# A change to a kernel

A Trainium2 kernel in raw Bass for eight cores. Each change is traced through the code before it is run; then its result is given, and at the end why.

## The inputs

From the reference program:

~~~python
D_MODEL = 1024
BATCH = 2
SEQ = 8192
DEPTH = 1
HEAD_DIM = 64
GRID_W = 64
NA_HEADS = 8
NA_KH_MAX = 8
NA_KW = 16
NA_QCB = NA_KW
NA_SPAN = 2 * NA_KW
SW_HEADS = 8
SW_KV_HEADS = 2
SW_WINDOW = 128
SW_BLOCK = 128
T5_BUCKETS = 32
T5_MAX_DIST = 128
FFN_HIDDEN = -(-8 * D_MODEL // (3 * 256)) * 256
A_W = NA_HEADS * HEAD_DIM
B_QW = SW_HEADS * HEAD_DIM
B_KVW = SW_KV_HEADS * HEAD_DIM
IN_WIDTHS = [A_W, A_W, A_W, B_QW, B_KVW, B_KVW, D_MODEL, D_MODEL]
IN_WIDTH = sum(IN_WIDTHS)
IN_SPLITS = list(np.cumsum(IN_WIDTHS)[:-1])
RMS_EPS = 1e-6
NEG_INF = -1e30
def setup_inputs(seed: int = 0) -> dict:
    key = jax.random.key(seed)
    ks = jax.random.split(key, 18)
    f32 = jnp.float32
    def w(k, shape, fan_in):
        return jax.random.normal(k, shape, f32) * fan_in ** -0.5
    def gain(k, shape):
        return 1.0 + 0.05 * jax.random.normal(k, shape, f32)
    return {
        "x": jax.random.normal(ks[0], (BATCH, SEQ, D_MODEL), f32),
        "norm_mix": gain(ks[1], (DEPTH, D_MODEL)),
        "w_in": w(ks[2], (DEPTH, D_MODEL, IN_WIDTH), D_MODEL),
        "q_norm_a": gain(ks[3], (DEPTH, HEAD_DIM)),
        "k_norm_a": gain(ks[4], (DEPTH, HEAD_DIM)),
        "rpb_a": 0.1 * jax.random.normal(ks[5], (DEPTH, 2 * NA_KH_MAX - 1, 2 * NA_KW - 1, NA_HEADS), f32),
        "q_norm_b": gain(ks[6], (DEPTH, HEAD_DIM)),
        "k_norm_b": gain(ks[7], (DEPTH, HEAD_DIM)),
        "sink_b": 1.0 + 0.5 * jax.random.normal(ks[8], (DEPTH, SW_HEADS), f32),
        "t5_table": 0.1 * jax.random.normal(ks[9], (T5_BUCKETS, SW_HEADS), f32),
        "w_branch_a": w(ks[10], (DEPTH, A_W, D_MODEL), A_W),
        "w_branch_b": w(ks[11], (DEPTH, B_QW, D_MODEL), B_QW),
        "w_out": w(ks[12], (DEPTH, D_MODEL, D_MODEL), D_MODEL),
        "norm_ffn": gain(ks[13], (DEPTH, D_MODEL)),
        "w_gate": w(ks[14], (DEPTH, D_MODEL, FFN_HIDDEN), D_MODEL),
        "w_up": w(ks[15], (DEPTH, D_MODEL, FFN_HIDDEN), D_MODEL),
        "w_down": w(ks[16], (DEPTH, FFN_HIDDEN, D_MODEL), FFN_HIDDEN),
    }
~~~

## The kernel

This version passes the check below. Parts that the changes do not touch are left out, as marked.

~~~python
import numpy as np
import concourse.bass as bass
import concourse.mybir as mybir
from concourse.bass_utils import run_bass_kernel_spmd
F32 = mybir.dt.float32
BF16 = mybir.dt.bfloat16
AF = mybir.ActivationFunctionType
ALU = mybir.AluOpType
AX = mybir.AxisListType
NCORES = 8
D = 1024
T = 8192
TOK = 2048
NT = 16
NE = 20
# ... lines 16 to 20 left out
MYBASE = 17920
SB_TOP = 229376
TOTAL = SB_TOP - MYBASE
_TILE_ORDER = np.arange(128).reshape(2, 8, 8).transpose(1, 0, 2).reshape(128)
def _t5_bucket(rel):
    half = 16
# ... lines 27 to 33 left out
def _build_tabA(rpb, s):
# ... lines 35 to 40 left out
    for v, cb in enumerate([0, 1, 3]):
# ... lines 42 to 45 left out
        dc = np.clip(kc[:, None] - qc[None, :], -15, 15) + 15
        for i in range(5):
# ... lines 48 to 50 left out
            if (i == 3 and s == 0) or (i == 4 and s == 3):
                ok = np.ones((128, 64), dtype=bool)
            vals = rpb[np.clip(dr + 7, 0, 14), dc, :]
            vals = np.where((ok & colok)[:, :, None], vals, np.float32(NEG))
            for hh in range(2):
                out[:, v, hh, :, i, :] = np.transpose(vals[:, :, order[hh]], (0, 2, 1))
    return np.ascontiguousarray(out.reshape(128, 6 * HS))
def _build_tabB(t5):
    out = np.full((3, 128, 8, 128), NEG, dtype=np.float32)
    k = _TILE_ORDER[:, None]
    q = _TILE_ORDER[None, :]
    for jb in range(3):
        rel = (jb - 1) * 128 + k - q
        ok = np.abs(rel) <= 128
        vals = t5[_t5_bucket(rel), :]
        vals = np.where(ok[:, :, None], vals, np.float32(NEG))
        out[jb] = np.transpose(vals, (0, 2, 1))
    return np.ascontiguousarray(np.transpose(out, (1, 0, 2, 3)).reshape(128, 3 * 1024))
def build_program():
    nc = bass.Bass("TRN2", target_bir_lowering=False)
    PE, DVE, ACT, POOL, SP = nc.tensor, nc.vector, nc.scalar, nc.gpsimd, nc.sync
    def din(name, shape, dt=F32):
        return nc.dram_tensor(name, list(shape), dt, kind="ExternalInput").ap()
    xe = din("xe", [NE * 128, D])
    w_grp = {"vA": din("w_va", [128, 4096]), "kA": din("w_ka", [128, 4096]), "qA": din("w_qa", [128, 4096]),
# ... lines 76 to 87 stand in the diff
    w_y = din("w_y", [8, 128, 1024])
    w_out = din("w_out", [128, 8192])
    w_gu = din("w_gu", [NFC, 128, 2048])
    w_dn = din("w_dn", [NFC, 128, 1024])
# ... lines 92 to 94 left out
    def at(name, shape, dt, rel):
        nbytes = int(np.prod(shape[1:])) * (4 if dt == F32 else 2)
        assert rel % 32 == 0, (name, rel)
        assert rel + nbytes <= TOTAL, (name, rel, nbytes, TOTAL)
        return nc.alloc_sbuf_tensor_at(name, list(shape), dt, offset=MYBASE + rel)
# ... lines 100 to 103 left out
    VB = at("VB", [128, 18, 2, 65], BF16, 70144)
    tabBsb = at("tabBsb", [128, 3, 1024], BF16, 74848)
    ZA = 80992
# ... lines 107 to 129 stand in the diff
    grow = at("grow", [1, D], F32, Z1 + 20480)
# ... lines 131 to 137 stand in the diff
    ZS = ZQ + 16384
    sq = [at("sq%d" % i, [128, 16, 65], F32, ZS + 4160 * i) for i in range(2)]
    qn = [at("qn%d" % i, [128, 1024], BF16, ZS + 8320 + 2048 * i) for i in range(3)]
    TAIL = ZS + 16384
    ssq = [at("ssq%d" % i, [128, 16], F32, TAIL + 64 * i) for i in range(3)]
    rstd = [at("rstd%d" % i, [128, 16], F32, TAIL + 192 + 64 * i) for i in range(3)]
    identf = at("identf", [128, 128], F32, TAIL + 384)
    assert TAIL + 384 + 512 <= CB
    VA = [at("VA%d" % i, [128, 10, 520], BF16, Z1 + 10400 * i) for i in range(2)]
    PT = [at("PT%d" % i, [128, 4, 320], BF16, Z1 + 20800 + 2560 * i) for i in range(6)]
    PR = [at("PR%d" % i, [128, 768], BF16, Z1 + 36160 + 1536 * i) for i in range(3)]
    ot = [at("ot%d" % i, [128, 256], BF16, Z1 + 40768 + 512 * i) for i in range(2)]
    ZG = Z1 + 42080
    wgr = [at("wgr%d" % i, [128, 8, 128], BF16, ZG + 2048 * i) for i in range(4)]
    assert ZG + 8192 + 4096 <= ZQ
# ... lines 153 to 167 left out
    assert ZF + 12288 + 2048 <= ZG
# ... lines 169 to 179 left out
    sgb = [at("sgb%d" % i, [128, 512], F32, x) for i, x in enumerate([ZB + 16384, ZS + 10240])]
    x2t = [at("x2t%d" % i, [128, D], F32, ZX + 4096 * i) for i in range(2)]
    d_at = [ZF + 12288, ZQ + 8192] + [ZO + 2048 * i for i in range(8)] + [ZX + 8192 + 2048 * i for i in range(4)]
    d_at += [ZB + 2048 * i for i in range(6)] + [CB, CB + 2048]
    WD = [at("WD%d" % j, [128, D], BF16, d_at[j]) for j in range(NFC)]
    ps = nc.alloc_psum_tensor("ps", [128, 4096], F32)
    def bank(k, n=1):
        return ps[:, 512 * k:512 * (k + n)]
    def bankbf(k, n=1):
        return ps[:, 512 * k:512 * (k + n)].bitcast(BF16)
    def sem(name):
# ... lines 191 to 206 stand in the diff
    s_recA, s_nA, s_otA, s_oA = sem("recA"), sem("nA"), sem("otA"), sem("oA")
    s_wg = [sem("wg%d" % i) for i in range(4)]
    s_gmm, s_tanh, s_sig = sem("gmm"), sem("tanh"), sem("sig")
    s_gst = [sem("gst%d" % i) for i in range(3)]
    s_sB, s_expB, s_mulB, s_pvB = sem("sB"), sem("expB"), sem("mulB"), sem("pvB")
    s_denB, s_recB, s_nB, s_otB, s_oB = sem("denB"), sem("recB"), sem("nB"), sem("otB"), sem("oB")
    s_wy = [sem("wy%d" % i) for i in range(8)]
    s_wout = sem("wout")
    s_gl = [sem("gl%d" % i) for i in range(6)]
    s_xl2 = [sem("xl2_%d" % i) for i in range(4)]
    s_st2 = [sem("st2_%d" % i) for i in range(4)]
    s_ya, s_yb, s_t1, s_t2, s_yadd = sem("ya"), sem("yb"), sem("t1"), sem("t2"), sem("yadd")
    s_xmm, s_res, s_sq2, s_var2, s_rs2 = sem("xmm"), sem("res"), sem("sq2"), sem("var2"), sem("rs2")
    s_h2, s_h2tr, s_h2T = sem("h2"), sem("h2tr"), sem("h2T")
    s_wgu = [sem("wgu%d" % j) for j in range(11)]
    s_wd = [sem("wd%d" % j) for j in range(6)]
    s_gu, s_silu, s_u, s_dmm, s_fin = sem("gu"), sem("silu"), sem("u"), sem("dmm"), sem("fin")
    s_x2l = [sem("x2l%d" % i) for i in range(2)]
    s_ost = [sem("ost%d" % i) for i in range(2)]
    SPAN = [0, 8, 24, 32]
    CBS = (0, 3, 1, 2)
    VAR = [0, 1, 1, 2]
# ... lines 229 to 235 stand in the diff
        return hTh, (e if e < 2 else e - 16) * 128
# ... lines 237 to 245 stand in the diff
        return 10 * (j // 4) + 3 + 2 * (j % 4)
# ... lines 247 to 255 stand in the diff
        STEPS += [("X", x // 2, x % 2), ("Y", (10 + x) // 8, (10 + x) % 8)]
    STEPS += [("X", x // 2, x % 2) for x in range(22, 32)]
    H2_AT = {STEPS.index(("X", t, 1)) + 2: t for t in range(NT)}
    TR_AT = {STEPS.index(("X", t, 1)) + 4: t for t in range(NT)}
    def pe_program():
        def x_turn(e):
            if e == 0:
                PE.wait_ge(s_ident, 1)
            PE.wait_ge(s_hs, e + 1)
            if e > 0:
                PE.wait_ge(s_hT, e)
            pT = bankbf(0)
            for c in range(8):
                ins = PE.transpose(out=pT[:, c * 128:(c + 1) * 128], in_=hb[e % 4][:, c * 128:(c + 1) * 128],
                                   identity=ident[:])
            ins.then_inc(s_xtr, 1)
# ... lines 272 to 277 stand in the diff
            PE.wait_ge(s_hT, e + 1)
            if e == 0:
# ... lines 280 to 291 stand in the diff
                if e == 1:
                    PE.wait_ge(s_w["kvB"], 16)
                ins = project(e, "kvB", bank(bk + 1)[:, 0:256])
            ins.then_inc(s_proj, 1)
# ... lines 296 to 305 stand in the diff
            ins.then_inc(s_ttr, 1)
        def q_group(tt):
# ... lines 308 to 320 stand in the diff
            if tt == 0:
                PE.wait_ge(s_w["qB"], 32)
            project(tt + 2, "qB", bank(bk + 1)).then_inc(s_proj, 1)
        def scores_A(n):
            hh, cb, kt = unitsA[n]
            q0, q1 = quads(kt)
# ... lines 327 to 334 stand in the diff
            if n < 10:
                PE.wait_ge(s_turn, NE + 2 * q1 + 2)
            for pl in range(2):
                p = 2 * hh + pl
                for par in range(2):
                    hp = 64 * par
                    k0 = kt * 256 + 4 * SPAN[cb]
                    ins = PE.matmul(bank(b0 + par)[:, pl * nq:(pl + 1) * nq],
# ... lines 343 to 346 left out
        def values_A(j):
            n = pv_unit(j)
# ... lines 349 to 355 stand in the diff
            if j % 8 == 0:
                PE.wait_ge(s_va[(j // 8) % 2], 16 * (j // 16 + 1))
            for a, k in enumerate([2 * m + 1, 2 * m + 2, 2 * m, 2 * m + 3]):
# ... lines 359 to 362 left out
                for h in range(4):
                    hd = 4 * hh + 2 * (h % 2) + h // 2
                    ins = PE.matmul(bank(bk)[:, 65 * (hd % 4):65 * (hd % 4) + 65],
                                    lhsT=PT[un % 6][:, h, c0:c0 + 128],
# ... lines 367 to 375 left out
            ins.then_inc(s_otA, 1)
        def gate(g):
# ... lines 378 to 387 stand in the diff
                ins = PE.matmul(bank(gate_bank(g)), lhsT=wgr[q % 4][:, c, :], rhs=hT[:, c, u * 512:(u + 1) * 512],
                                start=(c == 0), stop=(c == 7))
            ins.then_inc(s_gmm, 1)
        def scores_B(n):
# ... lines 392 to 397 left out
            for g in range(2):
                ins = PE.matmul(bank(b0 + g), lhsT=KBT[g * 64:(g + 1) * 64, (t + j) * 128:(t + j + 1) * 128],
                                rhs=QBT[g * 64:(g + 1) * 64, t], start=True, stop=True)
            ins.then_inc(s_sB, 1)
        def values_B(t):
# ... lines 403 to 409 stand in the diff
                n = 3 * t + j
                PE.wait_ge(s_mulB, n + 1)
                for h in range(8):
                    g = h // 4
                    ins = PE.matmul(bank(4 + g)[:, 65 * (h % 4):65 * (h % 4) + 65],
# ... lines 415 to 423 left out
        def branch(u, c):
# ... lines 425 to 433 left out
            for p in range(4):
                ins = PE.matmul(bank(k % 2), lhsT=WY[c][:, p, :], rhs=QAT[:, 4 * u:4 * u + 4, p, :],
# ... lines 436 to 445 left out
        def output(t, half):
# ... lines 447 to 451 left out
            x = 2 * t + half
            if x < 2:
                PE.wait_ge(s_tanh, 63 + x)
            else:
                PE.wait_ge(s_res, x - 1)
            for k in range(8):
                ins = PE.matmul(bank(6 + x % 2), lhsT=yT[u % 2][:, k, i * 128:(i + 1) * 128],
                                rhs=Wout[:, k, half * 512:(half + 1) * 512], start=(k == 0), stop=(k == 7))
# ... lines 460 to 472 left out
        PE.wait_ge(s_gv, 16)
        for half in range(2):
            ins = PE.matmul(bank(1 + half), lhsT=onesrow[:], rhs=grow[:, half * 512:(half + 1) * 512],
                            start=True, stop=True)
        ins.then_inc(s_gbc, 1)
        x_turn(0)
        for e in range(LEAD):
# ... lines 480 to 489 stand in the diff
        for tt in range(NT):
            q_group(tt)
            turn(NE - 2 + tt)
        gate(0)
        gate(1)
        turn(NE + 14)
        gate(2)
        turn(NE + 15)
# ... lines 498 to 529 left out
        for u in range(4):
            for j in range(NFC):
# ... lines 532 to 544 left out
                for c in range(8):
                    PE.matmul(bank(2 * s), lhsT=WGU[j][:, 0, c, :], rhs=hT[:, c, u * 512:(u + 1) * 512],
                              start=(c == 0), stop=(c == 7))
                for c in range(8):
                    ins = PE.matmul(bank(2 * s + 1), lhsT=WGU[j][:, 1, c, :], rhs=hT[:, c, u * 512:(u + 1) * 512],
                                    start=(c == 0), stop=(c == 7))
                ins.then_inc(s_gu, 1)
            for i in range(4):
# ... lines 553 to 556 left out
                elif tile == 1:
# ... lines 558 to 560 left out
                for c in range(2):
                    for j in range(NFC):
# ... lines 563 to 566 left out
                        ins = PE.matmul(bank(d0 + c), lhsT=uT[j][:, i * 128:(i + 1) * 128],
                                        rhs=WD[j][:, c * 512:(c + 1) * 512], start=(j == 0), stop=(j == NFC - 1))
                ins.then_inc(s_dmm, 1)
    def dve_program():
# ... lines 571 to 577 stand in the diff
            dst, c0 = hT_of(e)
            DVE.wait_ge(s_xtr, e + 1)
            DVE.tensor_copy(out=dst[:, :, c0:c0 + 128],
                            in_=bankbf(0).rearrange("p (a t) -> p a t", a=8)).then_inc(s_hT, 1)
        def reduce(m):
            nh = width(m) // 64
            DVE.wait_ge(s_sq, m + 1)
            if m >= 3:
                DVE.wait_ge(s_rstd, m - 2)
            DVE.tensor_reduce(out=ssq[m % 3][:, 0:nh], in_=sq[m % 2][:, 0:nh, :], axis=AX.X,
                              op=ALU.add).then_inc(s_red, 1)
        def normalize(m):
            w, nh, s = width(m), width(m) // 64, m % 3
            DVE.wait_ge(s_rstd, m + 1)
            if m >= 3:
                DVE.wait_ge(s_ttr, m - 2)
            DVE.tensor_tensor(
                out=qn[s][:, 0:w].rearrange("p (h d) -> p h d", d=64),
                in0=bank(proj_bank(m), 2)[:, 0:w].rearrange("p (h d) -> p h d", d=64),
                in1=rstd[s][:, 0:nh].unsqueeze(2).to_broadcast([128, nh, 64]), op=ALU.mult).then_inc(s_qn, 1)
        def weigh_A(n):
# ... lines 599 to 602 left out
            if n == 0:
                DVE.wait_ge(s_tab, 7)
# ... lines 605 to 618 left out
        def divide_A(j):
# ... lines 620 to 626 left out
            DVE.tensor_tensor(out=ot[i][:].rearrange("p (h d) -> p h d", d=64), in0=ov[:, :, 0:64],
                              in1=rdenA[i][:].unsqueeze(2).to_broadcast([128, 4, 64]),
                              op=ALU.mult).then_inc(s_nA, 1)
        def weigh_B(n):
            t, j = n // 3, n % 3
            DVE.wait_ge(s_expB, n + 1)
            if n == 0:
                DVE.wait_ge(s_tab, 10)
            if n >= 6:
                DVE.wait_ge(s_pvB, n // 3 - 1)
            DVE.tensor_tensor(out=PTb[n % 6][:], in0=PRb[n % 2][:], in1=tabBsb[:, j, :],
                              op=ALU.mult).then_inc(s_mulB, 1)
        def divide_B(t):
# ... lines 640 to 650 left out
            DVE.tensor_tensor(
                out=otb[t % 2][:].rearrange("p (r g d) -> p g r d", r=4, g=2), in0=ov[:, :, :, 0:64],
                in1=rdenB[:].rearrange("p (b h) -> p b h", b=2).unsqueeze(3).to_broadcast([128, 2, 4, 64]),
                op=ALU.mult).then_inc(s_nB, 1)
        def combine(k):
# ... lines 656 to 662 left out
            DVE.tensor_tensor(out=t1s[k % 2][:], in0=bank(k % 2), in1=gl[k % 6][:, 0:512],
                              op=ALU.mult).then_inc(s_t1, 1)
            DVE.wait_ge(s_yb, k + 1)
            DVE.tensor_tensor(out=t2s[k % 2][:], in0=bank(2 + k % 2), in1=gl[k % 6][:, 512:1024],
                              op=ALU.mult).then_inc(s_t2, 1)
        def residual(t, half):
            DVE.wait_ge(s_xmm, 2 * t + half + 1)
            if half == 0:
                DVE.wait_ge(s_xl2[t % 4], 16 * (t // 4 + 1))
            v = xt2[t % 4][:, half * 512:(half + 1) * 512]
            DVE.tensor_tensor(out=v, in0=bank(6 + half), in1=v, op=ALU.add).then_inc(s_res, 1)
        def h2_scale(t):
            DVE.wait_ge(s_rs2, t + 1)
            if t == 0:
                DVE.wait_ge(s_gv, 32)
            if t >= 2:
                DVE.wait_ge(s_h2tr, t - 1)
            DVE.scalar_tensor_tensor(out=h2b[t % 2][:], in0=xt2[t % 4][:], scalar=rs2[:, t:t + 1], in1=gvec[:],
# ... lines 681 to 717 stand in the diff
                divide_A(j)
        divide_A(31)
# ... lines 720 to 724 left out
        for i, (kind, a, b) in enumerate(STEPS):
# ... lines 726 to 734 left out
        for u in range(4):
            for j in range(NFC):
# ... lines 737 to 740 left out
                DVE.tensor_tensor(out=uT[j][:], in0=bank(2 * s + 1), in1=sgb[s][:], op=ALU.mult).then_inc(s_u, 1)
            for i in range(4):
# ... lines 743 to 745 left out
                DVE.tensor_tensor(out=x2t[tile % 2][:], in0=bank(4 + 2 * (i % 2), 2), in1=x2t[tile % 2][:],
                                  op=ALU.add).then_inc(s_fin, 1)
    def act_program():
        def x_square(e):
            ACT.wait_ge(s_xld[e % 8], 16 * (e // 8 + 1))
            if e >= 4:
                ACT.wait_ge(s_xtr, e - 3)
# ... lines 753 to 763 stand in the diff
            ACT.wait_ge(s_proj, m + 1)
            if m == 0:
                ACT.wait_ge(s_ones, 2)
            if width(m) == 640:
                ACT.activation(out=VB[:, m - 1, :, 0:64],
                               in_=bank(proj_bank(m) + 1)[:, 128:256].rearrange("p (h d) -> p h d", d=64),
                               func=AF.Copy).then_inc(s_vb, 1)
            if m >= 2:
                ACT.wait_ge(s_red, m - 1)
            ACT.activation(out=sq[m % 2][:, 0:nh, 0:64],
                           in_=bank(proj_bank(m), 2)[:, 0:w].rearrange("p (h d) -> p h d", d=64),
                           func=AF.Square).then_inc(s_sq, 1)
        def turned(m):
            pT = bankbf(turn_bank(m))
            ACT.wait_ge(s_ttr, m + 1)
            if m < NE:
                ins = ACT.activation(out=KAv[:, :, m // 2, :, m % 2, :],
                                     in_=pT[:, 0:512].rearrange("p (a b c) -> p a b c", b=8, c=16), func=AF.Copy)
                if width(m) == 640:
                    ins = ACT.activation(out=KBT[:, (m - 1) * 128:m * 128], in_=pT[:, 512:640], func=AF.Copy)
# ... lines 784 to 790 stand in the diff
                                         func=AF.Copy, scale=sc[:, 0:1])
            ins.then_inc(s_turn, 1)
        def exp_A(n):
# ... lines 794 to 798 left out
            ACT.activation(out=PR[n % 3][:, 0:4 * nq].rearrange("p (b x) -> p b x", b=2),
                           in_=bank(2 * (n % 2), 2).rearrange("p (b x) -> p b x", b=2)[:, :, 0:2 * nq],
                           func=AF.Exp).then_inc(s_expA, 1)
        def out_A(j):
# ... lines 803 to 805 left out
            ACT.activation(out=QAT[:, 4 * m:4 * m + 4, 2 * hh:2 * hh + 2, 32 * cb:32 * cb + 32].rearrange("p t a x -> p a t x"),
                           in_=bankbf(4 + j % 2)[:, 528:784].rearrange("p (a t x) -> p a t x", a=2, x=32),
                           func=AF.Copy).then_inc(s_oA, 1)
        def gate_tanh(g):
# ... lines 810 to 812 left out
            ACT.activation(out=th[g % 3][:], in_=bank(gate_bank(g)), func=AF.Tanh, scale=0.5).then_inc(s_tanh, 1)
        def exp_B(n):
# ... lines 815 to 818 left out
            ACT.activation(out=PRb[n % 2][:], in_=bank(b0, 2), func=AF.Exp).then_inc(s_expB, 1)
        def out_B(t):
            ACT.wait_ge(s_otB, t + 1)
            ACT.activation(
# ... lines 823 to 825 left out
                func=AF.Copy).then_inc(s_oB, 1)
# ... lines 827 to 834 left out
        def h2_copy(t):
            ACT.wait_ge(s_h2tr, t + 1)
            ACT.activation(out=hT[:, :, t * 128:(t + 1) * 128],
# ... lines 838 to 845 stand in the diff
                v = tabAsb[:, (k - 1) * HS:k * HS]
                ACT.activation(out=v, in_=v, func=AF.Exp).then_inc(s_tab, 1)
            else:
                if k == 7:
# ... lines 850 to 871 stand in the diff
            turned(NE - 2 + tt)
            if 1 <= tt <= 10:
                table_step(tt - 1)
        gate_tanh(0)
        gate_tanh(1)
        turned(NE + 14)
# ... lines 878 to 885 stand in the diff
                out_A(j)
            for g in GATE_AT[n]:
# ... lines 888 to 899 left out
        for i, (kind, a, b) in enumerate(STEPS):
# ... lines 901 to 906 left out
        for u in range(4):
            for j in range(NFC):
# ... lines 909 to 914 left out
                ACT.activation(out=sgb[s][:], in_=bank(2 * s), func=AF.Silu).then_inc(s_silu, 1)
    def pool_program():
# ... lines 917 to 924 stand in the diff
                               op0=ALU.mult, op1=ALU.add).then_inc(s_var, 1)
            POOL.wait_ge(s_var, e + 1)
# ... lines 927 to 938 stand in the diff
            POOL.wait_ge(s_red, m + 1)
            if m >= 3:
                POOL.wait_ge(s_qn, m - 2)
            POOL.tensor_tensor(out=rstd[s][:, 0:nh], in0=ssq[s][:, 0:nh], in1=mhalf[:, 0:nh],
                               op=ALU.pow).then_inc(s_rstd, 1)
# ... lines 944 to 947 left out
        def gate_sig(g):
# ... lines 949 to 951 left out
            POOL.wait_ge(s_tanh, g + 1)
            if g >= 3:
                POOL.wait_ge(s_gst[g % 3], 16 * (g // 3))
            POOL.tensor_scalar(out=sg[g % 3][:], in0=th[g % 3][:], scalar1=0.5, scalar2=0.5,
                               op0=ALU.mult, op1=ALU.add).then_inc(s_sig, 1)
# ... lines 957 to 966 left out
        def x2_rstd(t):
            POOL.wait_ge(s_sq2, t + 1)
            POOL.tensor_scalar(out=rs2[:, t:t + 1], in0=ssq2[:, t:t + 1], scalar1=1.0 / D, scalar2=EPS,
                               op0=ALU.mult, op1=ALU.add).then_inc(s_var2, 1)
# ... lines 971 to 974 left out
        POOL.memset(identf[:], 0.0).then_inc(s_setp, 1)
        POOL.wait_ge(s_setp, 1)
# ... lines 977 to 1002 stand in the diff
            if e == 12:
# ... lines 1004 to 1011 stand in the diff
            rsqrt(NE + tt)
        for g in range(3):
            gate_sig(g)
        for n in range(NA):
            for g in GATE_AT[n]:
                gate_sig(g)
            if n == 8:
                POOL.wait_ge(s_turn, 36)
# ... lines 1020 to 1025 left out
        POOL.dma_start(out=Wout[:].rearrange("p c n -> p (c n)"), in_=w_out).then_inc(s_wout, 16)
# ... lines 1027 to 1031 left out
        for i, (kind, a, b) in enumerate(STEPS):
            if kind == "Y":
                y_add(8 * a + b)
            elif b == 1:
# ... lines 1036 to 1041 left out
            for u, at_step in enumerate((13, 23, 39)):
# ... lines 1043 to 1060 left out
    def sp_program():
        def x_load(e):
            if e >= 4:
                SP.wait_ge(s_hs, max(e - 5, 1))
            SP.dma_start(out=xt[e % 8][:], in_=xe[e * 128:(e + 1) * 128, :]).then_inc(s_xld[e % 8], 16)
        def v_store(e):
            SP.wait_ge(s_vev, e + 1)
# ... lines 1068 to 1074 stand in the diff
                SP.wait_ge(s_pvA, 8 * (k - 1))
            SP.dma_start(
                out=VA[k % 2][:], in_=vscr.rearrange("k b h c x -> k (b h c) x")[:, c0:c0 + 128].rearrange(
                    "k n x -> n k x")).then_inc(s_va[k % 2], 16)
        def gate_store(g):
            q, u = g // 4, g % 4
            SP.wait_ge(s_sig, g + 1)
            SP.dma_start(out=gts[u, q // 2][:, (q % 2) * 512:(q % 2) * 512 + 512],
                         in_=sg[g % 3][:]).then_inc(s_gst[g % 3], 16)
        def gate_load(k):
            u, c = k // 8, k % 8
            if k >= 6:
                SP.wait_ge(s_t2, k - 5)
            for g in (8 * c + u, 8 * c + 4 + u):
                SP.wait_ge(s_gst[g % 3], 16 * (g // 3 + 1))
            SP.dma_start(out=gl[k % 6][:], in_=gts[u, c]).then_inc(s_gl[k % 6], 16)
        def x2_load(t):
            if t >= 4:
                SP.wait_ge(s_st2[t % 4], 16 * (t // 4))
                SP.wait_ge(s_h2, t - 3)
            SP.dma_start(out=xt2[t % 4][:], in_=xe[(t + 2) * 128:(t + 3) * 128, :]).then_inc(s_xl2[t % 4], 16)
        def x2_store(t):
            SP.wait_ge(s_res, 2 * t + 2)
            SP.dma_start(out=out[t * 128:(t + 1) * 128, :], in_=xt2[t % 4][:]).then_inc(s_st2[t % 4], 16)
        def x2t_load(tile):
            if tile < 2:
                SP.wait_ge(s_st2[tile], 64)
                SP.wait_ge(s_h2, 16)
            else:
                SP.wait_ge(s_ost[tile % 2], 16 * (tile // 2))
# ... lines 1105 to 1131 stand in the diff
            gate_store(g)
        for n in range(NA):
# ... lines 1134 to 1140 left out
        SP.wait_ge(s_hs, NE)
        SP.dma_start(out=gvec[:], in_=gffn.partition_broadcast(128)).then_inc(s_gv, 16)
        SP.wait_ge(s_oA, 32)
# ... lines 1144 to 1150 left out
        for i, (kind, a, b) in enumerate(STEPS):
# ... lines 1152 to 1156 left out
            elif b == 1:
# ... lines 1158 to 1160 left out
        for tile in range(NT):
            SP.wait_ge(s_fin, tile + 1)
            SP.dma_start(out=out[tile * 128:(tile + 1) * 128, :], in_=x2t[tile % 2][:]).then_inc(s_ost[tile % 2], 16)
            if tile + 2 < NT:
                x2t_load(tile + 2)
        SP.wait_ge(s_ost[0], 128)
        SP.wait_ge(s_ost[1], 128)
# ... lines 1168 to 1176 left out
def _host_inputs(x, norm_mix, w_in, q_norm_a, k_norm_a, rpb_a, q_norm_b, k_norm_b, sink_b, t5_table,
                 w_branch_a, w_branch_b, w_out, norm_ffn, w_gate, w_up, w_down):
    f = lambda a: np.ascontiguousarray(np.asarray(a, dtype=np.float32))
    x = f(x)
    wi = f(w_in[0]).reshape(8, 128, 4352)
    def cols(a, b):
        return f(wi[:, :, a:b].transpose(1, 0, 2)).reshape(128, -1)
    qb = wi[:, :, 1536:2048].reshape(8, 128, 2, 4, 64).transpose(1, 0, 3, 2, 4)
    gt = wi[:, :, 2304:4352].reshape(8, 128, 2, 8, 128).transpose(3, 2, 1, 0, 4)
    wba = f(w_branch_a[0]).reshape(4, 128, 8, 128).transpose(2, 1, 0, 3)
    wbb = f(w_branch_b[0]).reshape(2, 4, 64, 8, 128).transpose(3, 0, 2, 1, 4).reshape(8, 128, 4, 128)
    wg = f(w_gate[0]).reshape(8, 128, NFC, 128).transpose(2, 1, 0, 3)
    wu = f(w_up[0]).reshape(8, 128, NFC, 128).transpose(2, 1, 0, 3)
    shared = {
        "w_va": cols(1024, 1536), "w_ka": cols(512, 1024), "w_qa": cols(0, 512),
        "w_qb": f(qb).reshape(128, 4096), "w_kvb": cols(2048, 2304),
        "w_gt": f(gt).reshape(16, 128, 1024),
        "w_y": f(np.stack([wba, wbb], axis=2)).reshape(8, 128, 1024),
        "w_out": f(f(w_out[0]).reshape(8, 128, D).transpose(1, 0, 2)).reshape(128, 8 * D),
# ... lines 1196 to 1204 stand in the diff
    tabAs = [_build_tabA(rpb, s) for s in range(4)]
    in_maps = []
# ... lines 1207 to 1222 stand in the diff
def kernel(**inputs):
    if "nc" not in _CACHE:
# ... lines 1225 to 1228 left out
    outp = np.empty((2, T, D), dtype=np.float32)
    for c in range(NCORES):
        b, s = c // 4, c % 4
        o = np.empty((NT, 128, D), dtype=np.float32)
        o[:, _TILE_ORDER] = res.results[c]["out"].reshape(NT, 128, D)
        outp[b, s * TOK:(s + 1) * TOK] = o.reshape(TOK, D)
    return outp
~~~

## The check

Each version is built for the chip and then run in the instruction-level simulator with its race detector on. The run must end, and the outputs must be finite and agree with the reference within bounds. A version can fail by a data race, a semaphore race, a deadlock, NaN or inf, wrong values, a read of memory that it has not written, or a refusal by the build. The simulator fills memory that was never written with NaN and refuses most reads of bytes that still belong to an earlier tile.

## Change 1, to the kernel above

~~~diff
--- before.py
+++ after.py
@@ -76,12 +76,7 @@
              "qB": din("w_qb", [128, 4096]), "kvB": din("w_kvb", [128, 2048])}
     gmix = din("gmix", [1, D])
     gffn = din("gffn", [1, D])
-    qna = din("qna", [64, 1])
-    kna = din("kna", [64, 1])
-    qnb = din("qnb", [64, 1])
-    knb = din("knb", [64, 1])
-    sink = din("sink", [1, 8])
-    vmask = din("vmask", [128, NE])
+    consts = din("consts", [128, 32])
     tabA = din("tabA", [128, 6 * HS])
     tabB = din("tabB", [128, 3 * 1024])
     w_gt = din("w_gt", [16, 128, 1024])
@@ -107,23 +102,23 @@
     tabAsb = at("tabAsb", [128, 6 * HS], BF16, ZA)
     KAT = at("KAT", [128, 4, NE * 128], BF16, ZA + 15360)
     Z1 = ZA + 35840
-    CB = TOTAL - 5088
+    CB = TOTAL - 5216
     gvec = at("gvec", [128, D], F32, CB)
     ident = at("ident", [128, 128], BF16, CB + 4096)
     SM = CB + 4096 + 256
     qsA = at("qsA", [128, 1], F32, SM)
     qsB = at("qsB", [128, 1], F32, SM + 32)
-    gtmp = at("gtmp", [128, 4], F32, SM + 64)
     sinkexp = at("sinkexp", [128, 8], F32, SM + 96)
     mhalf = at("mhalf", [128, 16], F32, SM + 128)
     ssqx = at("ssqx", [128, NE], F32, SM + 192)
     rsx = at("rsx", [128, NE], F32, SM + 288)
     ssq2 = at("ssq2", [128, NT], F32, SM + 384)
     rs2 = at("rs2", [128, NT], F32, SM + 448)
-    vms = at("vms", [128, NE], F32, SM + 512)
+    cst = at("cst", [128, 32], F32, SM + 704)
+    vms = cst[:, 12:32]
     rdenA = [at("rdenA%d" % i, [128, 4], F32, SM + 608 + 32 * i) for i in range(2)]
     rdenB = at("rdenB", [128, 8], F32, SM + 672)
-    assert SM + 704 <= TOTAL
+    assert SM + 832 <= TOTAL
     Wsb = {"vA": at("WvA", [128, 8, 512], BF16, Z1), "kA": at("WkA", [128, 8, 512], BF16, Z1 + 8192),
            "kvB": at("WkvB", [128, 8, 256], BF16, Z1 + 16384)}
     xt = [at("xt%d" % i, [128, D], F32, 4096 * i) for i in range(8)]
@@ -131,7 +126,9 @@
     onesrow = at("onesrow", [1, 128], F32, Z1 + 24576)
     hTh = at("hTh", [128, 8, 512], BF16, Z1 + 36864)
     hb = [at("hb%d" % i, [128, D], BF16, Z1 + 25600 + 2048 * i) for i in range(4)]
-    vst = [at("vst%d" % i, [128, 8, 65], BF16, Z1 + 51200 + 1056 * i) for i in range(3)]
+    NV = 5
+    vst = [at("vst%d" % i, [128, 8, 65], BF16, Z1 + (51200 + 1056 * i if i < 3 else 33792 + 1056 * (i - 3)))
+           for i in range(NV)]
     ZQ = Z1 + 54368
     Wsb["qA"] = at("WqA", [128, 8, 512], BF16, ZQ)
     Wsb["qB"] = at("WqB", [128, 8, 512], BF16, ZQ + 8192)
@@ -191,16 +188,16 @@
         return nc.alloc_semaphore(name)
     s_setp, s_ident, s_ones = sem("setp"), sem("ident"), sem("ones")
     s_xld = [sem("xld%d" % i) for i in range(8)]
-    s_gv, s_vms, s_small = sem("gv"), sem("vms"), sem("small")
-    s_gbc, s_gvec = sem("gbc"), sem("gvec")
+    s_gv, s_cst, s_gbc = sem("gv"), sem("cst"), sem("gbc")
     s_w = {k: sem("w_" + k) for k in w_grp}
+    s_vA2 = sem("w_vA2")
     s_tabA, s_tabB = sem("tabA"), sem("tabB")
     s_stat, s_var, s_rsx, s_hs = sem("stat"), sem("var"), sem("rsx"), sem("hs")
     s_xtr, s_hT = sem("xtr"), sem("hT")
-    s_vmm, s_vev, s_vone, s_vone2 = sem("vmm"), sem("vev"), sem("vone"), sem("vone2")
-    s_vst = [sem("vst%d" % i) for i in range(3)]
+    s_vmm, s_vev, s_vone, s_scale = sem("vmm"), sem("vev"), sem("vone"), sem("scale")
+    s_vst = [sem("vst%d" % i) for i in range(NV)]
     s_proj, s_vb, s_sq, s_red = sem("proj"), sem("vb"), sem("sq"), sem("red")
-    s_rstd, s_qn, s_ttr, s_turn, s_qs = sem("rstd"), sem("qn"), sem("ttr"), sem("turn"), sem("qs")
+    s_rstd, s_qn, s_ttr, s_turn = sem("rstd"), sem("qn"), sem("ttr"), sem("turn")
     s_tab, s_zero = sem("tab"), sem("zero")
     s_va = [sem("va%d" % i) for i in range(2)]
     s_sA, s_expA, s_mulA, s_pvA = sem("sA"), sem("expA"), sem("mulA"), sem("pvA")
@@ -229,7 +226,7 @@
     NA, NB, NGATE = 80, 48, 64
     unitsA = [(hh, cb, kt) for cb in CBS for hh in range(2) for kt in range(10)]
     KAv = KAT[:].rearrange("p a (k b x c) -> p a k b x c", b=8, x=2, c=16)
-    VONES = (0, 1, 2, 3, 4, 18, 19)
+    VONES = (0, 1, 5, 6, 18, 19)
     def hT_of(e):
         if 2 <= e <= 17:
             return hT, (e - 2) * 128
@@ -237,9 +234,9 @@
     def width(m):
         return 1024 if m >= NE else 640 if 1 <= m <= 18 else 512
     def proj_bank(m):
-        return 2 * ((m - NE) % 3) if m >= NE else 1 + 2 * (m % 2)
+        return (3, 1, 6)[(m - NE) % 3] if m >= NE else 0 if m == 19 else 1 + 2 * (m % 2)
     def turn_bank(m):
-        return 6 + (m - NE) % 2 if m >= NE else 6
+        return 5 * ((m - NE) % 2) if m >= NE else 5
     def quads(kt):
         return max(kt - 2, 0), min(kt, 7)
     def pv_unit(j):
@@ -247,9 +244,14 @@
     PV_AT = {n: [j for j in range(32) if pv_unit(j) + 2 == n] for n in range(NA)}
     OT_AT = {n: [j for j in range(32) if pv_unit(j) + 4 == n] for n in range(NA)}
     GATE_AT = {n: range(3 + 29 * n // NA, 3 + 29 * (n + 1) // NA) for n in range(NA)}
-    LEAD = 3
+    LEAD = 5
+    FRONT = {}
+    for e in range(NE):
+        if e % 4 != 3:
+            FRONT[e] = LEAD + len(FRONT)
+    assert len(FRONT) == NE - LEAD and all(e <= FRONT[e] for e in FRONT)
     def gate_bank(g):
-        return 2 + g if g < 3 else 6 + g % 2
+        return 1 + g if g < 2 else 6 + g % 2
     GATE_B = {n: range(33 + 31 * n // NB, 33 + 31 * (n + 1) // NB) for n in range(NB)}
     STEPS = [("Y", 0, c) for c in range(8)] + [("Y", 1, 0), ("Y", 1, 1)]
     for x in range(22):
@@ -272,6 +274,8 @@
         def project(e, group, pb):
             src, c0 = hT_of(e)
             for c in range(8):
+                if e == 0 and group == "vA" and c == 4:
+                    PE.wait_ge(s_vA2, 16)
                 ins = PE.matmul(pb, lhsT=src[:, c, c0:c0 + 128], rhs=Wsb[group][:, c, :], start=(c == 0), stop=(c == 7))
             return ins
         def v_group(e):
@@ -280,12 +284,14 @@
                 PE.wait_ge(s_w["vA"], 16)
             if e >= 2:
                 PE.wait_ge(s_vev, e - 1)
-            project(e, "vA", bank(5 + 2 * (e % 2))).then_inc(s_vmm, 1)
+            project(e, "vA", bank(6 + e % 2)).then_inc(s_vmm, 1)
         def k_group(e):
             bk = proj_bank(e)
             if e == 0:
                 PE.wait_ge(s_w["kA"], 16)
-            if e >= 2:
+            if e == 19:
+                PE.wait_ge(s_hT, NE)
+            elif e >= 2:
                 PE.wait_ge(s_qn, e - 1)
             ins = project(e, "kA", bank(bk))
             if width(e) == 640:
@@ -296,10 +302,10 @@
         def turn(m):
             pT = bankbf(turn_bank(m))
             PE.wait_ge(s_qn, m + 1)
-            if m == NE + 1:
-                PE.wait_ge(s_vev, NE)
-            elif m > 0:
-                PE.wait_ge(s_turn, m if m <= NE else m - 1)
+            if 0 < m < NE:
+                PE.wait_ge(s_turn, m)
+            elif m > NE:
+                PE.wait_ge(s_turn, m - 1)
             for c in range(width(m) // 128):
                 ins = PE.transpose(out=pT[:, c * 128:(c + 1) * 128], in_=qn[m % 3][:, c * 128:(c + 1) * 128],
                                    identity=ident[:])
@@ -308,13 +314,12 @@
             bk = proj_bank(NE + tt)
             if tt == 0:
                 PE.wait_ge(s_hT, NE)
-                PE.wait_ge(s_qn, 19)
+                PE.wait_ge(s_qn, 18)
                 PE.wait_ge(s_w["qA"], 32)
             elif tt == 1:
-                PE.wait_ge(s_qn, 20)
+                PE.wait_ge(s_qn, 19)
             elif tt == 2:
-                PE.wait_ge(s_qn, 20)
-                PE.wait_ge(s_vev, 19)
+                PE.wait_ge(s_vev, NE)
             else:
                 PE.wait_ge(s_qn, NE + tt - 2)
             project(tt + 2, "qA", bank(bk))
@@ -327,8 +332,10 @@
             nq = 64 * (q1 - q0 + 1)
             b0 = 2 * (n % 2)
             if n == 0:
+                PE.wait_ge(s_turn, 35)
+                PE.wait_ge(s_tanh, 1)
+            elif n == 1:
                 PE.wait_ge(s_qn, 36)
-            elif n == 1:
                 PE.wait_ge(s_tanh, 2)
             else:
                 PE.wait_ge(s_expA, n - 1)
@@ -349,7 +356,7 @@
             hh, cb, kt = unitsA[n]
             m, base, bk = j % 4, n - kt, 4 + j % 2
             if j < 2:
-                PE.wait_ge(s_tanh, 3)
+                PE.wait_ge(s_turn, 36)
                 PE.wait_ge(s_zero, 1)
             else:
                 PE.wait_ge(s_oA, j - 1)
@@ -378,10 +385,8 @@
             q, u = g // 4, g % 4
             if u == 0:
                 PE.wait_ge(s_wg[q % 4], 16 * (q // 4 + 1))
-            if g < 3:
-                PE.wait_ge(s_qn, 35 if g == 2 else 34)
-            elif g < 5:
-                PE.wait_ge(s_turn, 36 if g == 3 else 35)
+            if g < 4:
+                PE.wait_ge(s_qn, 35 if g >= 2 else 34)
             else:
                 PE.wait_ge(s_tanh, g - 1)
             for c in range(8):
@@ -403,7 +408,7 @@
             if t == 0:
                 PE.wait_ge(s_oA, 32)
                 PE.wait_ge(s_vb, 18)
-                PE.wait_ge(s_vone2, 1)
+                PE.wait_ge(s_scale, 3)
             else:
                 PE.wait_ge(s_oB, t)
             for j in range(3):
@@ -480,10 +485,10 @@
             x_turn(e + 1)
             v_group(e)
         for e in range(NE):
-            if e + LEAD + 1 < NE:
-                x_turn(e + LEAD + 1)
-            if e + LEAD < NE:
-                v_group(e + LEAD)
+            if e in FRONT:
+                if FRONT[e] + 1 < NE:
+                    x_turn(FRONT[e] + 1)
+                v_group(FRONT[e])
             if e >= 2:
                 turn(e - 2)
             k_group(e)
@@ -571,7 +576,7 @@
         def h_scale(e):
             DVE.wait_ge(s_rsx, e + 1)
             if e == 0:
-                DVE.wait_ge(s_gvec, 2)
+                DVE.wait_ge(s_scale, 1)
             DVE.scalar_tensor_tensor(out=hb[e % 4][:], in0=xt[e % 8][:], scalar=rsx[:, e:e + 1], in1=gvec[:],
                                      op0=ALU.mult, op1=ALU.mult).then_inc(s_hs, 1)
         def h_copy(e):
@@ -681,37 +686,43 @@
                                      op0=ALU.mult, op1=ALU.mult).then_inc(s_h2, 1)
         DVE.wait_ge(s_setp, 2)
         DVE.tensor_copy(out=ident[:], in_=identf[:]).then_inc(s_ident, 1)
+        DVE.wait_ge(s_gbc, 1)
+        DVE.tensor_copy(out=gvec[:], in_=bank(1, 2)).then_inc(s_scale, 1)
         h_scale(0)
         for e in range(LEAD + 1):
             h_copy(e)
             h_scale(e + 1)
         for e in range(NE):
-            if e + LEAD + 2 < NE:
-                h_scale(e + LEAD + 2)
-            if e + LEAD + 1 < NE:
-                h_copy(e + LEAD + 1)
+            if e in FRONT:
+                if FRONT[e] + 2 < NE:
+                    h_scale(FRONT[e] + 2)
+                if FRONT[e] + 1 < NE:
+                    h_copy(FRONT[e] + 1)
             if e >= 1:
                 normalize(e - 1)
             reduce(e)
             if e == 1:
-                DVE.wait_ge(s_small, 144)
-                DVE.scalar_tensor_tensor(out=qsA[:], in0=gtmp[:, 0:1], scalar=8.0, in1=gtmp[:, 1:2],
+                DVE.wait_ge(s_cst, 16)
+                DVE.scalar_tensor_tensor(out=qsA[:], in0=cst[:, 0:1], scalar=8.0, in1=cst[:, 1:2],
                                          op0=ALU.mult, op1=ALU.mult)
-                DVE.scalar_tensor_tensor(out=qsB[:], in0=gtmp[:, 2:3], scalar=8.0, in1=gtmp[:, 3:4],
-                                         op0=ALU.mult, op1=ALU.mult).then_inc(s_qs, 1)
-                DVE.wait_ge(s_vms, 16)
+                DVE.scalar_tensor_tensor(out=qsB[:], in0=cst[:, 2:3], scalar=8.0, in1=cst[:, 3:4],
+                                         op0=ALU.mult, op1=ALU.mult).then_inc(s_scale, 1)
                 DVE.tensor_copy(out=VB[:, :, :, 64:65],
                                 in_=vms[:, 1:19].unsqueeze(2).unsqueeze(3).to_broadcast([128, 18, 2, 1])
-                                ).then_inc(s_vone2, 1)
+                                ).then_inc(s_scale, 1)
         for tt in range(NT):
             reduce(NE + tt)
             normalize(NE - 1 + tt)
+            if tt == 2:
+                DVE.wait_ge(s_proj, NE)
+                for i in (3, 4):
+                    DVE.wait_ge(s_vst[i], 16 * len(range(i, NE, NV)))
+            if 2 <= tt < 8:
+                DVE.memset(PT[tt - 2][:, :, 0:64], 0.0)
+                ins = DVE.memset(PT[tt - 2][:, :, 256:320], 0.0)
+                if tt == 7:
+                    ins.then_inc(s_zero, 1)
         normalize(NE + 15)
-        DVE.wait_ge(s_proj, NE)
-        for i in range(6):
-            DVE.memset(PT[i][:, :, 0:64], 0.0)
-            ins = DVE.memset(PT[i][:, :, 256:320], 0.0)
-        ins.then_inc(s_zero, 1)
         for n in range(NA):
             weigh_A(n)
             for j in PV_AT[n]:
@@ -753,11 +764,11 @@
             ACT.activation(out=hb[e % 4][:], in_=xt[e % 8][:], func=AF.Square,
                            accum_out=ssqx[:, e:e + 1]).then_inc(s_stat, 1)
         def v_copy(e):
-            i = e % 3
+            i = e % NV
             ACT.wait_ge(s_vmm, e + 1)
-            if e >= 3:
-                ACT.wait_ge(s_vst[i], 16 * (e // 3))
-            ACT.activation(out=vst[i][:, :, 0:64], in_=bank(5 + 2 * (e % 2)).rearrange("p (h d) -> p h d", d=64),
+            if e >= NV:
+                ACT.wait_ge(s_vst[i], 16 * (e // NV))
+            ACT.activation(out=vst[i][:, :, 0:64], in_=bank(6 + e % 2).rearrange("p (h d) -> p h d", d=64),
                            func=AF.Copy).then_inc(s_vev, 1)
         def square(m):
             w, nh = width(m), width(m) // 64
@@ -784,7 +795,7 @@
             else:
                 tt = m - NE
                 if tt == 0:
-                    ACT.wait_ge(s_qs, 1)
+                    ACT.wait_ge(s_scale, 2)
                 for dst, sc, c0 in ((QAT, qsA, 0), (QBT, qsB, 512)):
                     ins = ACT.activation(out=dst[:, tt],
                                          in_=pT[:, c0:c0 + 512].rearrange("p (a t) -> p a t", t=128),
@@ -838,8 +849,8 @@
                            in_=bankbf(4 + t % 2).rearrange("p (a t) -> p a t", a=8), func=AF.Copy).then_inc(s_h2T, 1)
         def table_step(k):
             if k == 0:
-                ACT.wait_ge(s_small, 144)
-                ACT.activation(out=sinkexp[:], in_=sinkexp[:], func=AF.Exp).then_inc(s_tab, 1)
+                ACT.wait_ge(s_cst, 16)
+                ACT.activation(out=sinkexp[:], in_=cst[:, 4:12], func=AF.Exp).then_inc(s_tab, 1)
             elif k < 7:
                 if k == 1:
                     ACT.wait_ge(s_tabA, 16)
@@ -850,22 +861,18 @@
                     ACT.wait_ge(s_tabB, 16)
                 v = tabBsb[:, k - 7, :]
                 ACT.activation(out=v, in_=v, func=AF.Exp).then_inc(s_tab, 1)
-        ACT.wait_ge(s_gbc, 1)
-        for half in range(2):
-            ACT.activation(out=gvec[:, half * 512:(half + 1) * 512], in_=bank(1 + half),
-                           func=AF.Copy).then_inc(s_gvec, 1)
         for e in range(4):
             x_square(e)
         for e in range(LEAD):
             v_copy(e)
             x_square(e + 4)
         for e in range(NE):
-            if e + LEAD < NE:
-                v_copy(e + LEAD)
+            if e in FRONT:
+                v_copy(FRONT[e])
             if e >= 2:
                 turned(e - 2)
-            if e + LEAD + 4 < NE:
-                x_square(e + LEAD + 4)
+            if e in FRONT and FRONT[e] + 4 < NE:
+                x_square(FRONT[e] + 4)
             square(e)
         for tt in range(NT):
             square(NE + tt)
@@ -878,8 +885,8 @@
         gate_tanh(2)
         turned(NE + 15)
         ACT.wait_ge(s_hT, NE)
-        for i in range(3):
-            ACT.wait_ge(s_vst[i], 16 * len(range(i, NE, 3)))
+        for i in range(NV):
+            ACT.wait_ge(s_vst[i], 16 * len(range(i, NE, NV)))
         for n in range(NA):
             exp_A(n)
             for j in OT_AT[n]:
@@ -917,8 +924,8 @@
         def load_w(k, part=0, parts=1):
             n = 8 // parts
             src = w_grp[k].rearrange("p (c n) -> p c n", c=8)
-            POOL.dma_start(out=Wsb[k][:, part * n:(part + 1) * n, :],
-                           in_=src[:, part * n:(part + 1) * n, :]).then_inc(s_w[k], 16)
+            POOL.dma_start(out=Wsb[k][:, part * n:(part + 1) * n, :], in_=src[:, part * n:(part + 1) * n, :]
+                           ).then_inc(s_vA2 if k == "vA" and part == 1 else s_w[k], 16)
         def x_rstd(e):
             POOL.wait_ge(s_stat, e + 1)
             POOL.tensor_scalar(out=rsx[:, e:e + 1], in0=ssqx[:, e:e + 1], scalar1=1.0 / D, scalar2=EPS,
@@ -927,12 +934,12 @@
             POOL.tensor_tensor(out=rsx[:, e:e + 1], in0=rsx[:, e:e + 1], in1=mhalf[:, 0:1],
                                op=ALU.pow).then_inc(s_rsx, 1)
         def v_ones(e):
-            if e >= 3:
-                POOL.wait_ge(s_vst[e % 3], 16 * (e // 3))
+            if e >= NV:
+                POOL.wait_ge(s_vst[e % NV], 16 * (e // NV))
             if e == 0:
-                POOL.wait_ge(s_vms, 16)
-                POOL.wait_ge(s_ones, 5)
-            POOL.tensor_copy(out=vst[e % 3][:, :, 64:65],
+                POOL.wait_ge(s_cst, 16)
+                POOL.wait_ge(s_ones, 2 + NV)
+            POOL.tensor_copy(out=vst[e % NV][:, :, 64:65],
                              in_=vms[:, e:e + 1].unsqueeze(1).to_broadcast([128, 8, 1])).then_inc(s_vone, 1)
         def rsqrt(m):
             nh, s = width(m) // 64, m % 3
@@ -977,26 +984,27 @@
         POOL.affine_select(out=identf[:], in_=identf[:], pattern=[[-1, 128]], compare_op=ALU.not_equal, fill=1.0,
                            base=0, channel_multiplier=1).then_inc(s_setp, 1)
         POOL.memset(mhalf[:], -0.5).then_inc(s_setp, 2)
-        load_w("vA")
+        load_w("vA", 0, 2)
+        load_w("vA", 1, 2)
+        load_w("kA")
+        load_w("kvB")
         for i in range(2):
             POOL.memset(sq[i][:, :, 64:65], 64.0 * EPS).then_inc(s_ones, 1)
-        for i in range(3):
+        for i in range(NV):
             POOL.memset(vst[i][:, :, 64:65], 1.0).then_inc(s_ones, 1)
         POOL.wait_ge(s_setp, 4)
-        x_rstd(0)
-        x_rstd(1)
-        load_w("kA")
-        x_rstd(2)
-        x_rstd(3)
-        load_w("kvB")
+        for e in range(4):
+            x_rstd(e)
         for e in range(LEAD):
-            v_ones(e)
+            if e in VONES:
+                v_ones(e)
             x_rstd(e + 4)
         for e in range(NE):
-            if e + LEAD + 4 < NE:
-                x_rstd(e + LEAD + 4)
-            if e + LEAD in VONES:
-                v_ones(e + LEAD)
+            if e in FRONT:
+                if FRONT[e] + 4 < NE:
+                    x_rstd(FRONT[e] + 4)
+                if FRONT[e] in VONES:
+                    v_ones(FRONT[e])
             rsqrt(e)
             if 2 <= e < 10 and e % 2 == 0:
                 load_w("qA" if e < 6 else "qB", (e // 2 - 1) % 2, 2)
@@ -1004,8 +1012,8 @@
                 POOL.dma_start(out=tabAsb[:], in_=tabA).then_inc(s_tabA, 16)
                 POOL.dma_start(out=tabBsb[:].rearrange("p a b -> p (a b)"), in_=tabB).then_inc(s_tabB, 16)
         POOL.wait_ge(s_proj, NE)
-        for i in range(3):
-            POOL.wait_ge(s_vst[i], 16 * len(range(i, NE, 3)))
+        for i in range(NV):
+            POOL.wait_ge(s_vst[i], 16 * len(range(i, NE, NV)))
         for q in range(3):
             load_wg(q)
         for tt in range(NT):
@@ -1068,7 +1076,7 @@
             if e in VONES:
                 SP.wait_ge(s_vone, VONES.index(e) + 1)
             SP.dma_start(out=vscr[e // 2, :, e % 2],
-                         in_=vst[e % 3][:].rearrange("p h d -> p (h d)")).then_inc(s_vst[e % 3], 16)
+                         in_=vst[e % NV][:].rearrange("p h d -> p (h d)")).then_inc(s_vst[e % NV], 16)
         def va_load(k):
             c0 = 4 * SPAN[CBS[k]]
             if k >= 2:
@@ -1105,27 +1113,22 @@
             SP.dma_start(out=x2t[tile % 2][:], in_=out[tile * 128:(tile + 1) * 128, :]).then_inc(s_x2l[tile % 2], 16)
         x_load(0)
         SP.dma_start(out=grow[:], in_=gmix).then_inc(s_gv, 16)
+        SP.dma_start(out=cst[:], in_=consts).then_inc(s_cst, 16)
         x_load(1)
-        SP.dma_start(out=vms[:], in_=vmask).then_inc(s_vms, 16)
-        x_load(2)
-        x_load(3)
-        for k, src in enumerate([qna, kna, qnb, knb]):
-            SP.dma_start(out=gtmp[0:64, k:k + 1], in_=src).then_inc(s_small, 16)
-            SP.dma_start(out=gtmp[64:128, k:k + 1], in_=src).then_inc(s_small, 16)
-        SP.dma_start(out=sinkexp[:], in_=sink.partition_broadcast(128)).then_inc(s_small, 16)
-        for e in range(4, 8):
+        SP.wait_ge(s_w["vA"], 16)
+        for e in range(2, 8):
             x_load(e)
         for e in range(LEAD):
             v_store(e)
             x_load(e + 8)
         for e in range(NE):
-            if e + LEAD < NE:
-                v_store(e + LEAD)
-            if e + LEAD + 8 < NE:
-                x_load(e + LEAD + 8)
+            if e in FRONT:
+                v_store(FRONT[e])
+                if FRONT[e] + 8 < NE:
+                    x_load(FRONT[e] + 8)
         SP.wait_ge(s_proj, NE)
-        for i in range(3):
-            SP.wait_ge(s_vst[i], 16 * len(range(i, NE, 3)))
+        for i in range(NV):
+            SP.wait_ge(s_vst[i], 16 * len(range(i, NE, NV)))
         va_load(0)
         va_load(1)
         for g in range(3):
@@ -1196,9 +1199,6 @@
         "w_gu": f(np.stack([wg, wu], axis=2)).reshape(NFC, 128, 2048),
         "w_dn": f(w_down[0]).reshape(NFC, 128, D),
         "gmix": f(norm_mix[0]).reshape(1, D), "gffn": f(norm_ffn[0]).reshape(1, D),
-        "qna": f(q_norm_a[0]).reshape(64, 1), "kna": f(k_norm_a[0]).reshape(64, 1),
-        "qnb": f(q_norm_b[0]).reshape(64, 1), "knb": f(k_norm_b[0]).reshape(64, 1),
-        "sink": f(sink_b[0]).reshape(1, 8),
         "tabB": _build_tabB(f(t5_table)),
     }
     rpb = f(rpb_a[0])
@@ -1207,16 +1207,19 @@
     for c in range(NCORES):
         b, s = c // 4, c % 4
         xe = np.zeros((NE * 128, D), dtype=np.float32)
-        valid = np.zeros((128, NE), dtype=np.float32)
+        consts = np.zeros((128, 32), dtype=np.float32)
+        for i, a in enumerate((q_norm_a, k_norm_a, q_norm_b, k_norm_b)):
+            consts[:, i] = np.tile(f(a[0]).reshape(64), 2)
+        consts[:, 4:12] = f(sink_b[0]).reshape(1, 8)
         for e in range(NE):
             r0 = 32 * s - 4 + 2 * e
             if r0 < 0 or r0 >= 128:
                 continue
             xe[e * 128:(e + 1) * 128] = x[b, r0 * 64:r0 * 64 + 128][_TILE_ORDER]
-            valid[:, e] = 1.0
+            consts[:, 12 + e] = 1.0
         m = dict(shared)
         m["xe"] = xe
-        m["vmask"] = valid
+        m["consts"] = consts
         m["tabA"] = tabAs[s]
         in_maps.append(m)
     return in_maps
~~~

### Trace

1. Hunks in order.
- Inputs: six small tensors become `consts` [128,32].
- SBUF: `CB` drops 128 bytes, `gtmp` goes, `cst` sits at SM+704, and `vms` is a slice of it. `vst` grows from 3 to 5 slots.
- Semaphores: `s_cst`, `s_scale`, `s_vA2` and `s_vst[5]` replace several others.
- `VONES`, `proj_bank`, `turn_bank`, `gate_bank`, `LEAD` and `FRONT` change.
- PE: the waits of projections, turns, gates, `scores_A` and `values_A` are rewritten.
- DVE: it writes `gvec`, and the PT memsets move into the q loop.
- ACT, POOL, SP: loops follow `FRONT`, the weight loads move forward, and SP waits on `s_w["vA"]`.
- Host: `consts` is filled.

2. Space. ZA = 80992, so Z1 = 116832, ZQ = 171200, ZS = 187584 and TAIL = 203968. TAIL+896 = 204864. TOTAL = 211456, hence CB = 206240, a multiple of 32, and 204864 fits. SM = 210592; `cst` covers 211296 to 211424, inside TOTAL. `rdenB` ends at SM+704, where `cst` begins. Any bounds against CB in the omitted allocation lines cannot be checked here.

3. New `vst` slots. Slot 3 starts at Z1+33792 and slot 4 ends at Z1+35888. `hb[3]` ends at Z1+33792 and `hTh` starts at Z1+36864. PT[5], Z1+33600 to 36160, overlaps, and it comes later (step 8).

4. Ones column. Invalid tiles are 0 and 1 for s = 0, and 18 and 19 for s = 3. With five slots, tiles 0 and 1 dirty slots 0 and 1, and tiles 5 and 6 restore them. Tiles 18 and 19 use slots 3 and 4 last. `v_ones(18)` waits for 16*3, the stores of 3, 8 and 13; `v_ones(5)` waits for 16. Does the store of tile 2 see its memset? SP earlier waited `s_vone` >= 1, which POOL raises after `POOL.wait_ge(s_ones, 2 + NV)` = 7, covering two `sq` and five `vst` memsets. Ordered.

5. FRONT. The keys are the e not equal to 3 mod 4, fifteen of them: FRONT[0]=5, FRONT[2]=7, FRONT[4]=8, FRONT[17]=18, FRONT[18]=19.
- PE: the lead does `x_turn` 0 to 5 and `v_group` 0 to 4; the loop continues with 6 and 5, and ends with `x_turn(19)` at e=17 and `v_group(19)` at e=18.
- DVE: the lead scales 0 to 6 and copies 0 to 5; e=0 scales 7 and copies 6; copy 19 comes at e=17.
- ACT squares 0 to 8 in the lead, then 9. POOL follows likewise. SP loads 0 to 12, then 13, up to 19 at FRONT=11.
- Could this lock? `x_square(8)` needs `s_xtr` 5, which `x_turn(4)` supplies before `v_group(3)`. `v_copy(5)` needs `v_store(0)`, which needs `s_vev` 1 and `s_vone` 1, both early. At e=0, `h_scale(7)` needs `x_square(7)`, from lead trip 3. No cycle appears. `k_group(e)` follows `v_group(e)`, whose `s_hT` wait covers its input.

6. Start-up. `load_w("vA", 1, 2)` signals `s_vA2`; PE waits it at c==4 of tile 0, and part 0 raises `s_w["vA"]` to 16. SP's `SP.wait_ge(s_w["vA"], 16)` depends on POOL issuing that DMA, and POOL has waited only on its own setup. The DMAs cast to bf16 on the POOL queue; the Trainium skill's DMA page permits a cast only there. `gvec` is copied by DVE from banks 1 and 2 after `s_gbc`. The next writer of bank 1, `k_group(0)`, follows `s_hT` from the same DVE queue, so it cannot overtake the copy. The fp32 PSUM read is legal for VectorE.

7. Banks, tiles below NE. V uses 6 and 7, guarded by `s_vev` e-1. Turns use 5, guarded by `s_turn` m. Projections use 1-2 and 3-4, guarded by `s_qn` e-1. Tile 19 uses bank 0, width 512, after `PE.wait_ge(s_hT, NE)`, so the last x copy has left it.
- Tile 20: banks 3-4, last tile 17; `s_qn` 18 fits.
- Tile 21: banks 1-2, last tile 18; `s_qn` 19 fits.
- Tile 22: banks 6-7; `s_vev` 20 fits.
- Tile 23: banks 3-4 again; `s_qn` 21 covers tile 20.
- Turn 20: bank 0, no `s_turn` wait. Does tile 19's normalize still read it? `s_qn` 21 includes normalize 19, and its square preceded that.
- Turn 21: bank 5; `s_turn` 20 covers turn 19. Turn 22: bank 0; `s_turn` 21 covers turn 20.

The PSUM page of the Trainium skill makes a shared bank and quadrant a collision even for two readers. ACT's squares and DVE's normalize of one bank are chained through `s_sq`, `s_red` and `s_rstd`.

8. PT memsets. At tt=2 DVE waits `s_proj` 20 and `s_vst[3]`, `s_vst[4]` = 64, four stores each (3, 8, 13, 18 and 4, 9, 14, 19). PT also covers `grow`, `onesrow` and `hb`. The first two were read before `s_gbc`; `hb` was read before `s_xtr` 20, awaited in `h_copy(19)`. WkvB ends at Z1+20480, below PT's 20800. The trips 2 to 7 clear PT[0] to PT[5], and the last raises `s_zero`, which `values_A` awaits. The waits need only earlier PE work and SP stores, so q_group progress is not blocked: `q_group(2)` needs just `s_vev`, and `q_group(3)` needs normalize 20, issued at tt=1.

9. Gates and attention. Tile 33 used 1-2, 34 used 6-7, 35 used 3-4. Gates 0 and 1 (banks 1, 2) wait `s_qn` 34; gates 2 and 3 (6, 7) wait 35; gate 4 waits `s_tanh` 3, freeing bank 6. `scores_A(0)` takes banks 0 and 1: turn 34 is in bank 0, `s_turn` 35 frees it, and `s_tanh` 1 frees bank 1. `scores_A(1)` takes 2 and 3: `s_tanh` 2 and `s_qn` 36. `values_A` takes 4 and 5: `s_turn` 36 implies normalize 35 and empties bank 5. Every bank change has its release.

10. Constants. `s_scale` rises 1 (`gvec`), 2 (`qsB`, after `qsA`), 3 (`VB` ones), all on DVE. ACT waits 2, PE waits 3. Every first reader of `cst` (DVE, ACT `table_step(0)`, POOL `v_ones(0)`) waits `s_cst` 16. Host columns 0 to 3, 4 to 11 and 12 to 31 match the device slices; the 64 gains are tiled twice, as the two halves were loaded before.

11. Weighing. No fault was found. The riskiest new access is the early memset of PT[5] over `vst[3]` and `vst[4]`, closed by `DVE.wait_ge(s_vst[i], 16 * len(range(i, NE, NV)))`. Next is turn 20 in bank 0, closed by `PE.wait_ge(s_qn, m + 1)`. The forecast is a pass, with residual doubt over the omitted allocation lines.

Verdict before the run: it passes the check (chance of passing: 87 in 100).

### Result

The version passed the check. It also gave the right result on a Trainium2 chip.

## Why change 1 passed

A near version failed with a semaphore race:

~~~text
SemaphoreRace: SP (I-10594) waits for semaphore $114 w_vA >= 16, which can be met by Pool (I-9955) (incremented it to 16) and also by Pool (I-9956) (incremented it to 32): on hardware the wait may pass after either.
~~~

From that version to this one (the hunks that bear on the fault; 5 others are left out):

~~~diff
--- before.py
+++ after.py
@@ -191,11 +191,12 @@
     s_gv, s_cst, s_gbc = sem("gv"), sem("cst"), sem("gbc")
     s_w = {k: sem("w_" + k) for k in w_grp}
+    s_vA2 = sem("w_vA2")
     s_tabA, s_tabB = sem("tabA"), sem("tabB")
     s_stat, s_var, s_rsx, s_hs = sem("stat"), sem("var"), sem("rsx"), sem("hs")
     s_xtr, s_hT = sem("xtr"), sem("hT")
-    s_vmm, s_vev, s_vone, s_vone2 = sem("vmm"), sem("vev"), sem("vone"), sem("vone2")
+    s_vmm, s_vev, s_vone, s_scale = sem("vmm"), sem("vev"), sem("vone"), sem("scale")
     s_vst = [sem("vst%d" % i) for i in range(NV)]
     s_proj, s_vb, s_sq, s_red = sem("proj"), sem("vb"), sem("sq"), sem("red")
-    s_rstd, s_qn, s_ttr, s_turn, s_qs = sem("rstd"), sem("qn"), sem("ttr"), sem("turn"), sem("qs")
+    s_rstd, s_qn, s_ttr, s_turn = sem("rstd"), sem("qn"), sem("ttr"), sem("turn")
     s_tab, s_zero = sem("tab"), sem("zero")
     s_va = [sem("va%d" % i) for i in range(2)]
@@ -274,10 +275,12 @@
             src, c0 = hT_of(e)
             for c in range(8):
-                if e == 0 and group == "vA" and c % 4 == 0:
-                    PE.wait_ge(s_w["vA"], 16 + 4 * c)
+                if e == 0 and group == "vA" and c == 4:
+                    PE.wait_ge(s_vA2, 16)
                 ins = PE.matmul(pb, lhsT=src[:, c, c0:c0 + 128], rhs=Wsb[group][:, c, :], start=(c == 0), stop=(c == 7))
             return ins
         def v_group(e):
             PE.wait_ge(s_hT, e + 1)
+            if e == 0:
+                PE.wait_ge(s_w["vA"], 16)
             if e >= 2:
                 PE.wait_ge(s_vev, e - 1)
@@ -920,6 +925,6 @@
             n = 8 // parts
             src = w_grp[k].rearrange("p (c n) -> p c n", c=8)
-            POOL.dma_start(out=Wsb[k][:, part * n:(part + 1) * n, :],
-                           in_=src[:, part * n:(part + 1) * n, :]).then_inc(s_w[k], 16)
+            POOL.dma_start(out=Wsb[k][:, part * n:(part + 1) * n, :], in_=src[:, part * n:(part + 1) * n, :]
+                           ).then_inc(s_vA2 if k == "vA" and part == 1 else s_w[k], 16)
         def x_rstd(e):
             POOL.wait_ge(s_stat, e + 1)
~~~

The place that could break most easily is the split load of `vA`. POOL issues `load_w("vA", 0, 2)` and `load_w("vA", 1, 2)` back to back, and SP now waits `SP.wait_ge(s_w["vA"], 16)` before its later x loads.

In the near version both halves incremented `s_w["vA"]`. The message says that SP's wait for `w_vA >= 16` could be met by Pool I-9955 (to 16) or by Pool I-9956 (to 32).

The deciding rule is the message's: one wait must not be satisfiable by two increments that nothing orders. The DMA page of the Trainium skill gives the reason on the chip. A DMA's 16 increments come from engines that finish separately, and two DMAs in flight on one semaphore can together fill a count before the first has landed.

Here `s_vA2 if k == "vA" and part == 1 else s_w[k]` gives each half its own semaphore. Only part 0 can bring `s_w["vA"]` to 16, so SP's wait and that of `v_group(0)` each have one meaning. `PE.wait_ge(s_vA2, 16)` at `c == 4` covers chunks 4 to 7, the columns of part 1.

The halves of `qA` still share a semaphore, but their printed PE wait is for 32, the full total. The other differing lines printed here replace `s_qs` and `s_vone2` by `s_scale`; the message does not concern them.

The trace in hindsight. The forecast was right. Step 6 decided it: "`load_w("vA", 1, 2)` signals `s_vA2`; PE waits it at c==4 of tile 0, and part 0 raises `s_w["vA"]` to 16." It names the two semaphores but tested SP's wait only for a lock, never asking whether a second increment could meet it. Step 11 ranked the memset of PT[5] and turn 20 first, though the near version broke at SP's wait.

Step 2 left allocations against CB open, and step 11 carried that doubt; the pass settles it for the build. The chip run gave the right result.

To carry over. When one load is split into two DMAs in flight together, check that every wait on a partial count, including one added on another engine, has a semaphore that the other half does not increment.
